# A change to a kernel

A Trainium2 kernel in raw Bass. Each change is traced through the code before it is run; then its result is given, and at the end why.

## The inputs

From the reference program:

~~~python
D_MODEL = 1024
BATCH = 1
SEQ = 256
DEPTH = 2
N_EVEN = (DEPTH + 1) // 2
N_ODD = DEPTH // 2
D_FF = 2816
N_MOD = 9
EPS = 1e-6
ATT_HEADS = 4
ATT_QK_DIM = 64
ATT_V_DIM = 2 * ATT_QK_DIM
QK_COLS = ATT_HEADS * 2 * ATT_QK_DIM
ATT_WIDTH = ATT_HEADS * ATT_V_DIM
Q_BLOCK = 128
POOL_WINDOWS = (2, 4, 8, 16)
POOL_GROUPS = len(POOL_WINDOWS)
POOL_WIDTH = D_MODEL // 2
POOL_GROUP_DIM = POOL_WIDTH // POOL_GROUPS
AB_IN_WIDTH = 2 * QK_COLS + ATT_WIDTH + POOL_WIDTH
MIX_WIDTH = ATT_WIDTH + POOL_WIDTH
CONV_WIDTH = D_MODEL
CONV_K = 3
DN_HEADS = 4
DN_HEAD_DIM = 128
DN_KEY_DIM = DN_HEADS * DN_HEAD_DIM
DN_VAL_DIM = DN_HEADS * DN_HEAD_DIM
DN_CONV = 4
DN_CHUNK = 64
CV_CHANNELS = 512
CV_KERNEL = 31
MLA_HEADS = 4
MLA_Q_LORA = 384
MLA_KV_LORA = 256
MLA_NOPE = 128
MLA_ROPE = 64
MLA_V = 128
ATTN_BLOCK = 128
ROPE_THETA = 10000.0
N_BRANCHES = 3
DEEPNORM_ALPHA = (2 * DEPTH) ** 0.25
DEEPNORM_BETA = (8 * DEPTH) ** -0.25
NORM_EPS = 1e-5
D_IN = sum(IN_SIZES)
def setup_inputs(seed=0):
    out = dict(first_inputs(seed))
    for name, value in second_inputs(seed + 1).items():
        if name != "x":
            out[name + "_2"] = value
    return out
def setup_inputs(seed=0):
    import zlib
    import numpy as np
    out = dict(_drawn_inputs(seed))
    spreads = {}
    factors = {'qk_norm_g': 3.956,
     'lambda_q1': 8.0,
     'lambda_q2': 2.885,
     'subln_g': 2.708,
     'b_gate_2': 8.0,
     'dn_a_log_2': 4.011,
     'dn_dt_bias_2': 3.927,
     'dn_norm_w_2': 8.0,
     'cv_glu_b_2': 8.0,
     'cv_dw_b_2': 8.0,
     'cv_ln_g_2': 8.0,
     'cv_ln_b_2': 8.0,
     'cv_b_pw2_2': 8.0,
     'mla_q_norm_w_2': 8.0,
     'mla_w_uq_2': 2.761,
     'mla_kv_norm_w_2': 8.0}
    for name, (base, spread) in spreads.items():
        noise = np.random.default_rng([zlib.crc32(name.encode()), seed]).standard_normal(out[name].shape)
        drawn = base * np.exp(spread * noise) if base else spread * noise
        out[name] = jnp.asarray(drawn.astype(out[name].dtype))
    for name, factor in factors.items():
        out[name] = (out[name] * factor).astype(out[name].dtype)
    return out
~~~

## The kernel

This version passes the check below. Parts that the changes do not touch are left out, as marked.

~~~python
import math
from contextlib import ExitStack
import concourse.bass as bass
from concourse import mybir
F32 = mybir.dt.float32
F32R = mybir.dt.float32r
BF16 = mybir.dt.bfloat16
I32 = mybir.dt.int32
ALU = mybir.AluOpType
ACT = mybir.ActivationFunctionType
AX = mybir.AxisListType.X
ds = bass.ds
P = 128
T = 256
TT = T // P
D = 1024
KT = D // P
DFF = 2816
PAIRS = DFF // 256
RAW_RING, HI_RING = 5, 4
LEAD = 1
CH = 2048
HEADS = 4
# ... lines 24 to 30 left out
FFN_CH = 2 + 3 * (PAIRS - 1)
# ... lines 32 to 39 left out
EARLY = 4
# ... lines 41 to 45 left out
GATES = 3
MIX_MEM = 12288
def block_kernel(nc, a, out):
    keep = ExitStack()
    with keep:
        def sb(name, shape, dt=F32):
            return keep.enter_context(nc.sbuf_tensor(name, shape, dt))
        def sem(name):
            return keep.enter_context(nc.semaphore(name))
# ... lines 55 to 68 left out
        ident = sb("ident", [P, P])
        ones = sb("ones", [P, P])
# ... lines 71 to 108 left out
        def flat(t):
            names = " ".join(f"d{i}" for i in range(len(t.shape) - 1))
            return t[:].rearrange(f"p {names} -> p ({names})") if len(t.shape) > 2 else t[:]
# ... lines 112 to 120 left out
        ada_acc = carve(6, D)
        gate_row = carve(GATES, D)
        ada_raw = [flat(spare), flat(probs), flat(out_sb)] + [gate_row[:, i, :] for i in range(GATES)]
        inv_count = carve(4, T)
        pool_w = carve(4, P)
        vpad = carve(2, T + 2)
        a_rows = carve(P, parts=85)
        b_rows = carve(2, P, parts=72)
        a_cols = carve(85)
        b_cols = carve(2, 72)
        c_act = carve(KT)
        mod = carve(18, KT)
        norm_col = carve(6, KT)
# ... lines 134 to 157 left out
        xn = shaped(flat(diag), (TT, D))
# ... lines 159 to 195 left out
        par = flat(out_sb)
        rows1, rows2, rows3 = par[0:58, 576:704], par[0:48, 704:832], par[0:124, 832:960]
        kr_ab = weights[0:KR_AB, :]
        raw_d, d_hi, d_lo = flat(work), flat(y_hi), flat(y_lo)
        level_tmp = weights[:, 0:P]
        count_b = weights[:, P:P + 1].bitcast(I32)
        turns = shaped(mix_mem[:, 5 * D:5 * D + 4 * T], (4, T))
        pos_i, angle, turns_f, rope_k = turns[:, 0, :].bitcast(I32), turns[:, 1, :], turns[:, 2, :], turns[:, 3, :].bitcast(I32)
        ps = keep.enter_context(nc.psum_tensor("ps", [P, 8, 512], F32))
        landed = [sem(f"landed{i}") for i in range(RAW_RING)]
        hi_ready = sem("hi_ready")
        lo_ready = sem("lo_ready")
        chunk_used = sem("chunk_used")
# ... lines 209 to 214 stand in the diff
        gate_in = sem("gate_in")
        gate_mm = sem("gate_mm")
        gate_added = sem("gate_added")
# ... lines 218 to 226 left out
        c_ready = sem("c_ready")
# ... lines 228 to 234 left out
        w_ready = sem("w_ready")
        x_hi_ready = sem("x_hi_ready")
        x_lo_ready = sem("x_lo_ready")
# ... lines 238 to 241 left out
        gu_ready = sem("gu_ready")
# ... lines 243 to 247 left out
        lo_half = sem("lo_half")
# ... lines 249 to 332 left out
        A_FFN = (0, FFN_CH + A0_CH, 2 * FFN_CH + A0_CH, 3 * FFN_CH + A0_CH + A1_CH)
# ... lines 334 to 370 left out
        def landing(grp, u):
            if grp == 0:
                return u % ADA_SLOTS, u // ADA_SLOTS + 1
            if grp == 1:
                slot = (0, 1, 2, 6, 7)[u % 5]
                return slot, u // 5 + (4 if slot < 3 else 1)
            n = GROUPS[grp][2] - GROUPS[2][2] + u
            return n % 3, n // 3 + 14
# ... lines 379 to 390 left out
        def gu_bank(i, t):
            return EARLY if (i, t) == (1, 0) else t
# ... lines 393 to 400 left out
            return 7 + 3 * l + j
        def call_n(l, j):
# ... lines 403 to 408 stand in the diff
            return l * 11 + (22 + (0, 4, 7)[j] + 2 * t + b + 1)
        def mod_group(n):
            return (0, 1, 1, 2, 3, 3)[n]
# ... lines 412 to 425 left out
        @block.sync
        def _(sp):
# ... lines 428 to 434 stand in the diff
                n = src.shape[-1]
                dst = raw[s][:, 0:kt * n].rearrange("p (k n) -> p k n", k=kt)
                if kt > 1:
                    sp.dma_start(dst[:, kt // 2:kt, :], src[:, kt // 2:kt, :]).then_inc(landed[s], 16)
                    sp.dma_start(dst[:, 0:kt // 2, :], src[:, 0:kt // 2, :]).then_inc(landed[s], 16)
                else:
                    sp.dma_start(dst[:, :, 0:n // 2], src[:, :, 0:n // 2]).then_inc(landed[s], 16)
                    sp.dma_start(dst[:, :, n // 2:n], src[:, :, n // 2:n]).then_inc(landed[s], 16)
                at.n += 1
            def load_gu(wg, wu, start, half, wait=True):
                s = slot_free(wait)
                dst = raw[s][:].rearrange("p (k n) -> p k n", k=4)
                ks = slice(4 * half, 4 * half + 4)
                sp.dma_start(dst[:, :, 0:256], cols_of(wg, start)[:, ks, :]).then_inc(landed[s], 16)
                sp.dma_start(dst[:, :, 256:512], cols_of(wu, start)[:, ks, :]).then_inc(landed[s], 16)
                at.n += 1
            def cols_of(w, start, n=256):
# ... lines 452 to 470 stand in the diff
                dst = raw_d.rearrange("p (k n) -> p k n", k=2)
                sp.dma_start(dst[:, 0:1, :], src[:, 0:1, :]).then_inc(d_landed, 16)
                sp.dma_start(dst[:, 1:2, :], src[:, 1:2, :]).then_inc(d_landed, 16)
                if gains:
                    ln_gains(*gains)
                pair(PAIRS - 2)
            def ln_gains(l, j):
                for i, part in enumerate("gb"):
                    sp.dma_start(gain_shift[:, i, :], bc(a[f"ln{j + 1}_{part}_2"][l:l + 1, :], (P, D)))\
# ... lines 480 to 501 left out
            def load_kr_ab(w):
                s = slot_free(True)
                dst = raw[s][:, 0:KT * KR_AB].rearrange("p (k n) -> p k n", k=KT)
                sp.dma_start(dst[:, :, 0:64], cols_of(w, C_KR, 64)).then_inc(landed[s], 16)
                sp.dma_start(dst[:, :, 64:KR_AB], cols_of(w, C_AB, 8)).then_inc(landed[s], 16)
# ... lines 507 to 513 left out
                    (53, 77, a["conv_w"].rearrange("o j (t p) -> (o j t) p", p=P))]
            for lo_, hi_, src in rows:
                sp.dma_start(a_rows[lo_:hi_, :], src).then_inc(params_in, 16)
# ... lines 517 to 526 stand in the diff
            mix_a1()
            ffn_a(1, 1, 5)
            assert at.n == A_CHUNKS
            ffn_start(a["ffn1_w_gate_2"][0], a["ffn1_w_up_2"][0])
            for l in range(2):
                ffn_rest(lay("ffn1_w_gate_2", l), lay("ffn1_w_up_2", l), lay("ffn1_w_down_2", l), 3 * l + 6, (l, 0))
                w_in = lay("w_in_2", l)
                for half in range(2):
                    load(cols_of(w_in, C_GATE, 512)[:, 4 * half:4 * half + 4, :], 4)
                for j in range(8):
                    if j == 3:
                        load_kr_ab(w_in)
                    load(cols_of(w_in, 256 * j), KT)
# ... lines 540 to 552 left out
                sp.wait_ge(s_mm, l + 1)
# ... lines 554 to 559 left out
                sp.wait_ge(o_mm, l + 1)
# ... lines 561 to 566 left out
                sp.wait_ge(y_lo_ready, call_y(l, 4))
# ... lines 568 to 577 left out
            for t in range(TT):
                for half in range(2):
                    cols = slice(512 * half, 512 * half + 512)
                    sp.wait_ge(h_ready, at_half(border_b(1, 2), t, half))
                    sp.dma_start(out[0, t * P:(t + 1) * P, cols], xt[:, t, cols]).then_inc(stored, 16)
            sp.wait_ge(stored, 32 * TT)
        @block.gpsimd
        def _(pool):
# ... lines 586 to 592 left out
            def ada_unit(m, k, slot):
                l, m = divmod(m, 9)
                w = a["w_ada"][l].rearrange("(k p) n -> p k n", p=P)
                pool.dma_start(ada_raw[slot].rearrange("p (o n) -> p o n", o=1), w[:, k:k + 1, D * m:D * m + D])\
                    .then_inc(ada_landed[slot], 16)
# ... lines 598 to 606 left out
            g.memset(ident[:], 0.0)
# ... lines 608 to 612 left out
            select(ident[:], ALU.not_equal, 1.0, 0, [[-1, P]], 1)
            select(cmask, ALU.is_ge, NEG, 0, [[-1, P]], 1)
            select(half_sel[:, 0:1], ALU.is_ge, 0.0, QK_DIM - 1, [[0, 1]], -1)
            select(half_sel[:, 1:2], ALU.is_ge, 0.0, -QK_DIM, [[0, 1]], 1)
            pool.drain().then_inc(const_ready, 1)
# ... lines 618 to 624 stand in the diff
                for j in range(2):
                    pool.dma_start(qk_gain[64 * half:64 * half + 64, j:j + 1],
                                   a["qk_norm_g"][0, j, :].rearrange("(p o) -> p o", o=1)).then_inc(params2_in, 16)
# ... lines 628 to 632 left out
            def gate_bias(n, l, m):
                pool.dma_start(gate_row[:, n % GATES, :], bc(a["b_ada"][l:l + 1, D * m:D * m + D], (P, D)))\
                    .then_inc(gate_in, 16)
            def ada_group(grp):
                m0, width, unit0 = GROUPS[grp]
                pool.wait_ge(ada_used, unit0)
# ... lines 639 to 646 left out
                for u in range(KT * width):
                    if grp == 1 and u == 3:
                        pool.wait_ge(xt_done, at_half(0, 1, 1))
                    if u >= LANDINGS[grp]:
                        pool.wait_ge(ada_used, unit0 + u - LANDINGS[grp] + 1)
# ... lines 652 to 720 left out
            for l in range(2):
                pool.wait_ge(h_ready, at_half(3 * l + 6, 1, 1))
# ... lines 723 to 760 left out
        def _(pe):
            at = Place()
            def take(j=0):
                pe.wait_ge(lo_ready, at.n + j + 1)
                return (at.n + j) % HI_RING, (at.n + j) % RAW_RING
            def used(last):
                last.then_inc(chunk_used, 1)
                at.n += 1
            def split_mm(dst, wh, wl, vh, vl, start, stop_):
                pe.matmul(dst, wh, vh, start=start, stop=False, skip_group_check=True)
                pe.matmul(dst, wh, vl, start=False, stop=False, skip_group_check=True)
                return pe.matmul(dst, wl, vh, start=False, stop=stop_, skip_group_check=True)
            def cols_chunk(bank, vh, vl, kt=KT, n=256, waits=None, order=None, first=0, ms=None):
                s = take()
# ... lines 775 to 782 left out
                        last = split_mm(dst, h[:, k, m * P:m * P + P], lw[:, k, m * P:m * P + P],
                                        vh[:, first + k, :], vl[:, first + k, :], i == 0, i == kt - 1)
# ... lines 785 to 791 stand in the diff
                    for i in range(4):
                        k = 4 * half + i
                        last = pe.transpose(ps[:, 4 + 2 * t + half, i * P:i * P + P], src[:, t, k * P:k * P + P], ident[:])
                    last.then_inc(xt_done, 1)
            def gate_up(s, half, t, bank=None, ks=range(4)):
                dst = ps[:, t if bank is None else bank, :]
                h = w_hi[s[0]][:].rearrange("p (k n) -> p k n", k=4)
                lw = w_lo[s[1]][:].rearrange("p (k n) -> p k n", k=4)
                xs = slice(t * P, t * P + P)
                for i in ks:
                    k = 4 * half + i
                    last = split_mm(dst, x_hi[:, k, xs], x_lo[:, k, xs], h[:, i, :], lw[:, i, :],
                                    k == 0, k == KT - 1)
                return last
# ... lines 806 to 825 left out
            def turn_hid(tiles):
                for t in tiles:
                    for k in range(2):
                        at_ = (2 * t + k) * P
                        last = pe.transpose(ps[:, 2, at_:at_ + P], hid[:, at_:at_ + P], ident[:])
                last.then_inc(hid_turned, 1)
            def gate_sum(grp, n):
                j = gate_blocks(grp)[n // 2]
                if n == 0:
                    pe.wait_ge(ada_used, GROUPS[grp][2] + KT * len(gate_blocks(grp)))
                else:
                    pe.wait_ge(gate_added, gates_before(grp) + n)
                pe.matmul(ps[:, 3, :], ones[:], ada_acc[:, j, 512 * (n % 2):512 * (n % 2) + 512], start=True, stop=True)\
                    .then_inc(gate_mm, 1)
            def mod_cols(grp):
                n = 32 * len(col_blocks(grp))
                pe.wait_ge(gate_added, gates_before(grp + 1))
# ... lines 843 to 848 stand in the diff
                def gates(n):
                    if grp is not None and n < 2 * len(gate_blocks(grp)):
                        gate_sum(grp, n)
                def rows(s, half, bank, col):
                    h = w_hi[s[0]][:].rearrange("p (k n) -> p k n", k=4)
                    lw = w_lo[s[1]][:].rearrange("p (k n) -> p k n", k=4)
                    both = ps[:, bank, :].rearrange("p (a n) -> p a n", a=2)
                    for i in range(4):
                        k = 4 * half + i
                        pe.matmul(both, h[:, i, col:col + P], x_both[:, :, k, :], start=(k == 0), stop=False,
                                  skip_group_check=True)
                        last = pe.matmul(ps[:, bank, T:2 * T], lw[:, i, col:col + P], x_hi[:, k, :], start=False,
                                         stop=(k == KT - 1), skip_group_check=True)
                    return last
                def row_pair(i):
# ... lines 864 to 871 left out
                    if turned_before:
                        turn_hid((0, 1))
                        rows(s, 0, g1, P)
                        s2 = take(1)
                        rows(s2, 1, g0, 0)
                        rows(s2, 1, u0, T).then_inc(gu_ready, 1)
# ... lines 878 to 881 left out
                    else:
# ... lines 883 to 887 left out
                        rows(s, 1, u0, T).then_inc(gu_ready, 1)
# ... lines 889 to 894 left out
                def pair(i, with_gates=False):
# ... lines 896 to 902 left out
                    used(gate_up(s, 0, 1))
                    if with_gates:
                        gates(0)
                    if not by_rows(f, i - 1):
                        turn_hid((0, 1))
                    s = take()
                    gate_up(s, 1, 0).then_inc(gu_ready, 1)
                    used(gate_up(s, 1, 1))
                    if with_gates:
                        gates(1)
                    s = take()
                    pe.wait_ge(hid_lo_ready, f * 12 + i)
                    down(*rows_in(s), 0)
# ... lines 916 to 948 stand in the diff
                made(1, 0)
                used(down(*rows_in(s), 0, True))
                alike = PAIRS - 1 if grp is None else PAIRS - 2
                for i in range(2, alike):
                    pair(i)
                if grp is not None:
                    pair(PAIRS - 2, with_gates=True)
                n = PAIRS - 1
                sa = take()
                made(n - 1, 0)
                gate_up(sa, 0, 0)
                made(n - 1, 1)
                turn_hid((0, 1))
                sb_ = take(1)
                gate_up(sb_, 1, 0).then_inc(gu_ready, 1)
# ... lines 964 to 1007 left out
            def attention(item0, heads, score, v_tiles, first=None, fill=None, last_turn=None):
# ... lines 1009 to 1018 left out
                def turn(it):
# ... lines 1020 to 1038 left out
                for it in range(8):
                    if it == 7 and last_turn:
                        last_turn()
                    turn(it)
# ... lines 1043 to 1047 left out
            pe.wait_ge(const_ready, 1)
            pe.wait_ge(const_dve, 1)
            pe.wait_ge(params_in, 6 * 16)
# ... lines 1051 to 1068 stand in the diff
                lw = w_lo[s[1]][:].rearrange("p (k n) -> p k n", k=4)
                xs = slice(t * P, t * P + P)
                for i in parts:
# ... lines 1072 to 1075 left out
            def mix_a0():
                slots = [take()]
                x_ready(1, 0, 0)
                by_tokens(slots[0], 0, 0, 0)
                slots.append(take(1))
                x_ready(1, 0, 1)
# ... lines 1082 to 1086 left out
                pe.wait_ge(mod_ready, mod_group(1) + 1)
                pe.matmul(ps[:, 3, 400:402], ones[0:64, :], lam_prod[:], start=True, stop=True).then_inc(lam_mm, 1)
# ... lines 1089 to 1133 left out
                def pool_sums():
# ... lines 1135 to 1137 left out
                    for i in range(4):
                        dst = ps[:, 4 + i // 2, T * (i % 2):T * (i % 2) + T]
                        pe.matmul(dst, u_tok[:, 0, i * P:i * P + P], band0[:, i, :], start=True, stop=False,
                                  skip_group_check=True)
# ... lines 1142 to 1178 left out
                s1, s2 = out_slots[1], take(1)
# ... lines 1180 to 1182 left out
                s3 = take(2)
                out_rows(s3, (2, 3), 0, final=True).then_inc(acc_ready, 1)
# ... lines 1185 to 1190 left out
            def mix_a1():
                s0 = take()
                x_ready(4, 0, 0)
                by_tokens(s0, 0, 0, 0)
                s1 = take(1)
# ... lines 1196 to 1198 left out
                s2 = take(2)
# ... lines 1200 to 1205 left out
                s3 = take()
                by_tokens(s3, 4, 0, 1)
                used(by_tokens(s3, 4, 1, 3))
                def turn(j):
# ... lines 1210 to 1228 left out
                s0 = take()
# ... lines 1230 to 1249 left out
            def mix_b(l):
# ... lines 1251 to 1263 left out
                s0 = take()
                x_ready(c, 0, 0)
                by_tokens(s0, 0, 0, 3)
                s1 = take(1)
# ... lines 1268 to 1275 left out
                def gates_turned(pair):
                    for m in range(2):
                        for t in range(TT):
                            at_ = (2 * pair + m) * P
# ... lines 1280 to 1354 left out
                def solve_mm(s, bank, i, lhs, rhs, keep_sum):
                    at_ = (i % 4) * P
                    if s == 1:
                        return pe.matmul(ps[:, bank, at_:at_ + P], lhs[:, i, :], rhs[:, i, :], start=not keep_sum, stop=True,
                                         skip_group_check=True)
# ... lines 1360 to 1369 left out
                for h in range(2):
                    pe.matmul(ps[:, 2 + h, :], ident[:], emat[:, 4 * h:4 * h + 4, :], start=True, stop=True,
                              skip_group_check=True)
                pe.wait_ge(tok_done, l + 1)
                for h in range(2):
                    for i, cs in half(h):
                        last = pe.matmul(ps[:, 6 + h, cs], emat[:, i, :], ident[:], start=(i % 4 == 0), stop=True,
                                         skip_group_check=True)
# ... lines 1378 to 1499 left out
                def score(h, j, b, dst):
                    pe.matmul(dst, q_nope[:, h, P * b:P * b + P], k_nope[:, h, 0:P * (b + 1)], start=True, stop=False,
                              skip_group_check=True)
                    pe.matmul(dst, q_rope[:, h // 2, P * b:P * b + P], k_halves[:, h % 2, 0:P * (b + 1)], start=False, stop=False,
                              skip_group_check=True)
# ... lines 1505 to 1544 left out
            for l in range(2):
                def turn_params():
# ... lines 1547 to 1549 left out
                    pe.transpose(ps[:, 3, 128:176], rows2[:], ident[0:48, 0:48]).then_inc(lay_turned, 1)
# ... lines 1551 to 1553 left out
                ffn(l * 2 + 5, border_b(l, 1), xt, xt, last=l == 1)
        @block.scalar
        def _(act):
# ... lines 1557 to 1559 left out
            def convert():
                chunk_here()
                round_of(slice(0, chunk_cols(at.n))).then_inc(hi_ready, 1)
                at.n += 1
# ... lines 1564 to 1570 stand in the diff
                chunk_here()
                round_of(slice(0, chunk_cols(at.n) // 2))
            def second_half():
                n = chunk_cols(at.n)
                round_of(slice(n // 2, n)).then_inc(hi_ready, 1)
                at.n += 1
            def ahead(n):
                while at.n < min(n + lead[0], ALL_CHUNKS):
                    convert()
            def chunk_done(n):
                act.wait_ge(chunk_used, n + 1)
            def squared(c, t):
                dst = flat(spare) if (c, t) == (2, 0) else x_work[:, t, :]
                for half in range(2):
                    if c:
                        act.wait_ge(x_new, at_half(c - 1, t, half))
                    cols = slice(512 * half, 512 * half + 512)
                    f(dst[:, cols], xt[:, t, cols], ACT.Square, scale=1.0 / math.sqrt(D),
                      accum_out=sq_sum[:, t, half:half + 1]).then_inc(squares, 1)
            def normed(c, t):
                act.wait_ge(rstd_ready, 2 * c + t + 1)
                for half in range(2):
                    cols = slice(512 * half, 512 * half + 512)
# ... lines 1594 to 1602 stand in the diff
                        last = f(x_fm[:, t, k, :], turned_x(t, half)[:, i, :], ACT.Identity,
                                 bias=mod[:, 3 * c, k:k + 1], scale=norm_col[:, c, k:k + 1])
                    last.then_inc(w_ready, 1)
            def rounded_x(c, t):
                for half in range(2):
                    act.wait_ge(xt_done, at_half(c, t, half))
                    f(x_hi[:, 4 * half:4 * half + 4, t * P:t * P + P], turned_x(t, half), ACT.Copy).then_inc(x_hi_ready, 1)
            def ffn(f_no, b, back, front=None, back_next=None):
                def row_copies(i, t):
                    ts = slice(t * T, t * T + T)
                    g_bank, u_bank = row_banks(t)
                    if t == 0:
                        act.wait_ge(gu_ready, f_no * PAIRS + (i + 1))
                        act.wait_ge(hid_made, f_no * (2 * PAIRS) + 2 * i)
                        act.wait_ge(hid_lo_ready, f_no * 12 + i)
# ... lines 1618 to 1620 left out
                    f(hid[:, ts], ps[:, u_bank, 0:T], ACT.Copy).then_inc(row_copied, 1)
                def silu(i, t, n):
                    if by_rows(f_no, i):
# ... lines 1624 to 1626 left out
                        act.wait_ge(gate_summed, 2 * row_pairs(f_no, i) + (t + 1))
                        f(silu_g[:, t * T:t * T + T], silu_g[:, t * T:t * T + T], ACT.Silu).then_inc(gate_read, 1)
                        return
                    if t == 0:
                        act.wait_ge(gu_ready, f_no * PAIRS + (i + 1))
# ... lines 1632 to 1634 left out
                def hid_rounded(count, tiles):
                    if by_rows(f_no, count - 1):
                        act.wait_ge(hid_made, f_no * (2 * PAIRS) + 2 * count)
# ... lines 1638 to 1641 left out
                    act.wait_ge(hid_turned, turns(f_no, count))
# ... lines 1643 to 1669 left out
                act.wait_ge(d_landed, f_no * 32 + 32)
# ... lines 1671 to 1691 left out
            f(c_act[:], a_cols[:, 77:85], ACT.Silu).then_inc(c_ready, 1)
# ... lines 1693 to 1718 left out
            def y_round(count0, made, src, pair):
                act.wait_ge(y_made, made)
                f(y_hi[:, 2 * pair:2 * pair + 2, :], src[:, 2 * pair:2 * pair + 2, :], ACT.Copy)\
                    .then_inc(y_hi_ready, 1)
            def mix_a0(b):
# ... lines 1724 to 1729 left out
                for j in range(4):
                    ahead(b + j + 6)
                    chunk_done(b + j + 3)
                    src = ps[:, j % 2, :].rearrange("p (k n) -> p k n", k=2)
                    f(qk[:, 2 * j:2 * j + 2, :], src, ACT.Copy)
                    f(work[:, 2 * j:2 * j + 2, :], src, ACT.Square).then_inc(evac, 1)
# ... lines 1736 to 1740 left out
                def pool_out(i):
                    act.wait_ge(pool_mm, i // 2 + 1)
                    src = pooled_at(i)
                    col = a_cols[:, 49 + i:50 + i]
                    f(work[:, 4 + i, :], src, ACT.Copy, scale=col)
                    return f(y_hi[:, 4 + i, :], src, ACT.Copy, scale=col)
                def heads_out(t):
                    act.wait_ge(at_out, 4 * t + 4)
                    src = ps[:, t, :].rearrange("p (h n) -> p h n", h=HEADS)
                    f(heads_by_half[:, t, :, :], src, ACT.Copy)
                    f(work[:, 0:4, t * P:t * P + P], src, ACT.Square).then_inc(hd_sq, 1)
                def heads_round(t):
                    act.wait_ge(y_made, t + 1)
                    ts = slice(t * P, t * P + P)
                    f(y_hi[:, 0:4, ts], work[:, 0:4, ts], ACT.Copy).then_inc(y_hi_ready, 1)
# ... lines 1756 to 1784 left out
                    ahead(n + 5)
                    y_round(4, 2 + j + 1, work, j)
            def norm_front(c):
# ... lines 1788 to 1794 stand in the diff
                ahead(e + 4)
                squared(c, 0)
                first_half()
                normed(c, 0)
                second_half()
                modulated(c, 0)
# ... lines 1801 to 1804 left out
            for t in range(TT):
                squared(0, t)
# ... lines 1807 to 1814 stand in the diff
            mixer_end(A_MIX[0] + 8, 2)
            a_ffn(1, 2)
            a_ffn(2, 3)
            modulated(4, 1)
# ... lines 1819 to 1822 left out
            def mix_b(l):
# ... lines 1824 to 1837 left out
                def gate_out(g):
# ... lines 1839 to 1845 left out
                    src = ps[:, 3 if g % 2 == 0 else 7, :] if br == 2 else bank(g)
# ... lines 1847 to 1967 left out
                for i in range(2):
                    src = ps[:, i, :].rearrange("p (k n) -> p k n", k=2)
                    f(work[:, 4 + 2 * i:6 + 2 * i, :], src, ACT.Copy)
                    f(y_hi[:, 4 + 2 * i:6 + 2 * i, :], src, ACT.Copy).then_inc(y_hi_ready, 1)
# ... lines 1972 to 1993 left out
        def _(dve):
# ... lines 1995 to 1997 left out
            def convert():
                dve.wait_ge(hi_ready, at.n + 1)
                rest_of(slice(0, chunk_cols(at.n))).then_inc(lo_ready, 1)
# ... lines 2001 to 2005 left out
            def first_half(told=False):
                if at.n < ALL_CHUNKS:
                    dve.wait_ge(hi_ready, at.n + 1)
                    last = rest_of(slice(0, chunk_cols(at.n) // 2))
                    if told:
                        last.then_inc(lo_half, 1)
            def second_half():
# ... lines 2013 to 2015 left out
                rest_of(slice(n // 2, n)).then_inc(lo_ready, 1)
                at.n += 1
            def ahead(n):
                while at.n < min(n + lead[0], ALL_CHUNKS):
                    convert()
            def chunk_done(n):
                dve.wait_ge(chunk_used, n + 1)
# ... lines 2023 to 2032 left out
            def mean_scales():
                v.scalar_tensor_tensor(out=rstd[:, 2:4], in0=small[:, 2:4], scalar=-1.0, in1=rstd[:, 0:2],
# ... lines 2035 to 2041 stand in the diff
                lo_of(x_lo[:, ks, ts], x_fm[:, t, ks, :], x_hi[:, ks, ts]).then_inc(x_lo_ready, 1)
            def x_lo_a(c, t, halves=(0, 1)):
                for half in halves:
                    x_hi_half(c, t, half)
                    dve.drain()
                    x_lo_half(t, half)
            def x_lo_b(c, t):
                ts = slice(t * P, t * P + P)
                for half in range(2):
                    ks = slice(4 * half, 4 * half + 4)
                    dve.wait_ge(x_hi_ready, at_half(c - 6, t, half))
                    lo_of(x_lo[:, ks, ts], ps[:, 4 + 2 * t + half, :].rearrange("p (k n) -> p k n", k=4), x_hi[:, ks, ts])\
                        .then_inc(x_lo_ready, 1)
# ... lines 2055 to 2064 left out
            def square_moment(c, t):
                dve.wait_ge(squares, at_half(c, t, 1))
                v.tensor_scalar(n_moment[:, t:t + 1], sq_sum[:, t, 0:1], sq_sum[:, t, 1:2], A_EPS, ALU.add, ALU.add)\
                    .then_inc(moments, 1)
# ... lines 2069 to 2094 left out
            def ada_unit(grp, u):
                j, k = ordered_blocks(grp)[u // KT], u % KT
                slot, turn = landing(grp, u)
                dve.wait_ge(ada_landed[slot], turn * 16)
                ck = c_act[:, k:k + 1]
                if k == 0:
                    v.tensor_scalar(ada_acc[:, j, :], ada_raw[slot], ck, None, ALU.mult).then_inc(ada_used, 1)
                else:
                    v.scalar_tensor_tensor(out=ada_acc[:, j, :], in0=ada_raw[slot], scalar=ck,
                                           in1=ada_acc[:, j, :], op0=ALU.mult, op1=ALU.add).then_inc(ada_used, 1)
# ... lines 2105 to 2133 left out
            def mod_finish(grp):
# ... lines 2135 to 2149 left out
                dve.drain().then_inc(mod_ready, 1)
            def ffn(f_no, b, back, border, grp=None, params=None):
                def row_sums(i, t):
                    ts = slice(t * T, t * T + T)
                    g_bank, u_bank = row_banks(t)
                    dve.wait_ge(row_copied, 2 * row_pairs(f_no, i) + (t + 1))
                    v.tensor_tensor(silu_g[:, ts], silu_g[:, ts], ps[:, g_bank, T:2 * T], ALU.add).then_inc(gate_summed, 1)
                    v.tensor_tensor(hid[:, ts], hid[:, ts], ps[:, u_bank, T:2 * T], ALU.add)
                def row_made(i, t):
                    ts = slice(t * T, t * T + T)
                    dve.wait_ge(gate_read, f_no * (2 * PAIRS) + (i * 2 + (t + 1)))
# ... lines 2161 to 2163 left out
                def made(i, t):
                    if by_rows(f_no, i):
                        if t == 0:
                            row_sums(i, 0)
                            row_sums(i, 1)
                            row_made(i, 0)
                        else:
                            row_made(i, 1)
                        return
                    if by_rows(f_no, i - 1):
                        dve.drain()
                    dve.wait_ge(gate_read, f_no * (2 * PAIRS) + (i * 2 + (t + 1)))
                    ts = slice(t * T, t * T + T)
                    v.scalar_tensor_tensor(out=hid[:, ts], in0=silu_g[:, ts], scalar=0.5, in1=ps[:, gu_bank(i, t), T:2 * T],
                                           op0=ALU.mult, op1=ALU.mult).then_inc(hid_made, 1)
                def hid_rest(count, tiles):
                    dve.wait_ge(hid_hi_ready, f_no * 12 + count)
# ... lines 2181 to 2228 left out
                else:
# ... lines 2230 to 2232 left out
                    late = 2 if grp == 1 else 0
# ... lines 2234 to 2243 left out
                dve.wait_ge(d_hi_ready, f_no + 1)
# ... lines 2245 to 2307 left out
            v.memset(ones[:], 1.0)
            v.memset(vpad[:], 0.0)
            dve.drain().then_inc(const_dve, 1)
            dve.wait_ge(rows_turned, 1)
            v.tensor_copy(a_cols[:], ps[:, 0, 0:85])
            v.tensor_copy(b_cols[:, 0, :], ps[:, 0, 128:200])
# ... lines 2314 to 2334 stand in the diff
                v.tensor_copy(cmask_b[:], cmask)
                v.tensor_copy(count_f, count_i[:])
# ... lines 2337 to 2345 left out
                v.tensor_scalar(sub_gain[:], a_cols[:, 48:49], 1.0 - LAM_INIT, None, ALU.mult)
# ... lines 2347 to 2375 left out
            def mixer_end(e, c, rows=None, rest=None):
# ... lines 2377 to 2383 left out
                x_lo_a(c, 0, (0,))
                def products(half):
                    if half:
                        x_lo_a(c, 0, (1,))
# ... lines 2388 to 2391 left out
                border_rest(c)
            def a_ffn(f_no, c, grp):
# ... lines 2394 to 2400 stand in the diff
                def root_spread(call):
                    head_scales(call, 4 + call, 16, 1.0 / QK_DIM, A_EPS)
# ... lines 2403 to 2432 left out
                def heads_rest(t):
                    ts = slice(t * P, t * P + P)
                    dve.wait_ge(y_hi_ready, t + 3)
                    lo_of(y_lo[:, 0:4, ts], work[:, 0:4, ts], y_hi[:, 0:4, ts]).then_inc(y_lo_ready, 1)
# ... lines 2437 to 2474 left out
            def mix_a1(b):
                ahead(b + 5)
                for j in range(4):
# ... lines 2478 to 2484 left out
                    for tap in range(3):
                        for i in range(2):
                            t = 2 * j + i
                            col = a_cols[:, 53 + 8 * tap + t:54 + 8 * tap + t]
# ... lines 2489 to 2512 left out
            def mix_b(l):
# ... lines 2514 to 2636 left out
                v.tensor_tensor(emat[:], bmat[:], bc(ident[:].unsqueeze(1), (P, 8, P)), ALU.add).then_inc(e_first, 1)
# ... lines 2638 to 2641 left out
                for c in range(2):
                    col = gl[:, 8, 4:8] if c == 0 else gl[:, 7, 0:4]
# ... lines 2644 to 2752 left out
                for m in range(KT):
                    src = ps[:, (7, 3, 4, 5)[m // 2], T * (m % 2):T * (m % 2) + T]
# ... lines 2755 to 2791 left out
            for l in range(2):
# ... lines 2793 to 2799 left out
                def ln_border(l, j):
                    def border(made, rest, n):
                        ahead(n + 1)
                        centred_x(call_n(l, j), 0, lambda half: dve.wait_ge(acc_ready, acc_count_b(l, j, 0, half)), made)
# ... lines 2804 to 2839 left out
~~~

## The check

Each version is built for the chip and then run in the instruction-level simulator with its race detector on. The run must end, and the outputs must be finite and agree with the reference within bounds. A version can fail by a data race, a semaphore race, a deadlock, NaN or inf, wrong values, a read of memory that it has not written, or a refusal by the build. The simulator fills memory that was never written with NaN and refuses most reads of bytes that still belong to an earlier tile. The race detector takes semaphore waits and drains, with what follows from them, as order. Queue order serves between TensorE's matmuls and transposes, except in the row-tile case below; on another engine it does not order a compute instruction's write after an earlier compute instruction's read, whatever the distance. It also counts as data races, when nothing orders them, two engines on one PSUM bank and 32-partition quadrant, reads included; two matmuls from different row tiles of one tiling mode into one bank and quadrant; and two Pool instructions in which different Q7 cores both read or both write the same 16 partitions, the cores being counted from each operand's start partition. A wait on an engine's compute instruction covers its earlier compute instructions. Most reads of SBUF or PSUM bytes last written under another tensor's name are refused, padding included.

## Change 1, to the kernel above

~~~diff
--- before.py
+++ after.py
@@ -209,6 +209,7 @@
         ada_landed = [sem(f"ada_landed{i}") for i in range(ADA_PLACES)]
         ada_used = sem("ada_used")
         cols_summed = sem("cols_summed")
+        first_half_mod = sem("first_half_mod")
         ada_reduced = sem("ada_reduced")
         mod_cols_mm = sem("mod_cols_mm")
         mod_ready = sem("mod_ready")
@@ -403,6 +404,11 @@
             return 6 + 3 * l + j
         def at_half(c, t, half):
             return 4 * c + (2 * t + half + 1)
+        def x_at(c, t, half):
+            return 2 * half + t + 1 if c == 0 else at_half(c, t, half)
+        ADA_BY_DVE = 12
+        def freed(n):
+            return 3 if n == 1 else n + 1
         def acc_count(c, t, b):
             return (0, 0, 4, 7, 11, 15, 18)[c] + (2 * t + b + 1)
         def acc_count_b(l, j, t, b):
@@ -428,7 +434,7 @@
             at = Place()
             def slot_free(wait):
                 if wait and at.n >= RAW_RING:
-                    sp.wait_ge(chunk_used, at.n - RAW_RING + 1)
+                    sp.wait_ge(chunk_used, freed(at.n - RAW_RING))
                 return at.raw_slot()
             def load(src, kt, wait=True):
                 s = slot_free(wait)
@@ -452,19 +458,21 @@
                 return w.rearrange("(k p) n -> p k n", p=P)[:, :, start:start + n]
             def rows_of(w, i):
                 return w.rearrange("(f k p) n -> p f k n", p=P, k=2)[:, i, :, :]
-            def ffn_start(wg, wu, late=False):
-                if late:
-                    sp.wait_ge(ada_used, 10)
+            def ffn_start(wg, wu):
                 load_gu(wg, wu, 0, 0)
-                if late:
-                    sp.wait_ge(ada_used, 16)
                 load_gu(wg, wu, 0, 1)
             def ffn_rest(wg, wu, wd, c, gains=None):
                 def pair(i):
                     load_gu(wg, wu, i * 256 + 256, 0)
                     load_gu(wg, wu, i * 256 + 256, 1)
                     load(rows_of(wd, i), 2)
-                for i in range(PAIRS - 2):
+                if c == 0:
+                    for u, (start, half) in ((2, (0, 0)), (7, (256, 0)), (10, (0, 1)), (11, (256, 1))):
+                        slot, turn = landing(0, u)
+                        sp.wait_ge(ada_landed[slot], turn * 16)
+                        load_gu(wg, wu, start, half)
+                    load(rows_of(wd, 0), 2)
+                for i in range(1 if c == 0 else 0, PAIRS - 2):
                     pair(i)
                 sp.wait_ge(x_lo_ready, at_half(c, 1, 1))
                 src = rows_of(wd, PAIRS - 1)
@@ -517,10 +525,11 @@
             sp.dma_start(b_rows[:, :, :], a["b_ada"].rearrange("l (r p) -> r l p", p=P)).then_inc(params_in, 16)
             for t in range(TT):
                 sp.dma_start(xt[:, t, :], a["x"][0, t * P:(t + 1) * P, :]).then_inc(x_in, 16)
-            def ffn_a(l, i, c, late=False):
-                ffn_start(a["ffn_wg"][l, i], a["ffn_wu"][l, i], late)
+            def ffn_a(l, i, c):
+                if c:
+                    ffn_start(a["ffn_wg"][l, i], a["ffn_wu"][l, i])
                 ffn_rest(a["ffn_wg"][l, i], a["ffn_wu"][l, i], a["ffn_wd"][l, i], c)
-            ffn_a(0, 0, 0, True)
+            ffn_a(0, 0, 0)
             mix_a0()
             ffn_a(0, 1, 2)
             ffn_a(1, 0, 3)
@@ -618,7 +627,10 @@
             for u in range(2 * KT):
                 if u >= ADA_SLOTS:
                     pool.wait_ge(ada_used, u - ADA_SLOTS + 1)
-                ada_unit(u // KT, u % KT, landing(0, u)[0])
+                slot, half, k = landing(0, u)[0], u // KT, u % KT
+                both = a["w_ada"][0].rearrange("(k p) n -> p k n", p=P)[:, k, 0:2 * D].rearrange("p (m n) -> p m n", m=2)
+                pool.dma_start(ada_raw[slot].rearrange("p (m n) -> p m n", m=2), both[:, :, 512 * half:512 * half + 512])\
+                    .then_inc(ada_landed[slot], 16)
                 if u == 10:
                     norm_power(0)
             for half in range(2):
@@ -785,7 +797,7 @@
                 if not ms or ms[-1] == n // P - 1:
                     used(last)
             def x_ready(c, t, half):
-                pe.wait_ge(x_lo_ready, at_half(c, t, half))
+                pe.wait_ge(x_lo_ready, x_at(c, t, half))
             def turn_x(c, t, src):
                 for half in range(2):
                     pe.wait_ge(h_ready, at_half(c, t, half))
@@ -843,6 +855,34 @@
                 pe.wait_ge(ada_reduced, grp)
                 pe.matmul(ps[:, 3, 0:n], quads[:], ada_red[:, 0:n // 32, :], start=True, stop=True)\
                     .then_inc(mod_cols_mm, 1)
+            def entry(f, c, src, made):
+                s0 = take()
+                x_ready(c, 0, 0)
+                gate_up(s0, 0, 0)
+                s1 = take(1)
+                x_ready(c, 0, 1)
+                gate_up(s1, 1, 0).then_inc(gu_ready, 1)
+                turn_x(c, 1, src)
+                if f > 4:
+                    s2 = (at.n + 2) % HI_RING, (at.n + 2) % RAW_RING
+                    pe.wait_ge(lo_half, f - 4)
+                    gate_up(s2, 0, 0, EARLY, (0, 1))
+                    pe.wait_ge(lo_ready, at.n + 3)
+                    gate_up(s2, 0, 0, EARLY, (2, 3))
+                else:
+                    s2 = take(2)
+                    gate_up(s2, 0, 0, EARLY)
+                x_ready(c, 1, 0)
+                used(gate_up(s0, 0, 1))
+                x_ready(c, 1, 1)
+                used(gate_up(s1, 1, 1))
+                s3 = take(1)
+                gate_up(s3, 1, 0, EARLY).then_inc(gu_ready, 1)
+                made(0, 0)
+                made(0, 1)
+                turn_hid((0, 1))
+                used(gate_up(s2, 0, 1))
+                used(gate_up(s3, 1, 1))
             def ffn(f, c, src, src_next, grp=None, params=None, last=False):
                 def made(i, t):
                     pe.wait_ge(hid_made, f * (2 * PAIRS) + (i * 2 + (t + 1)))
@@ -916,33 +956,33 @@
                     used(down(*rows_in(s), 1))
                     if with_gates:
                         gates(2)
-                s0 = take()
-                x_ready(c, 0, 0)
-                gate_up(s0, 0, 0)
-                s1 = take(1)
-                x_ready(c, 0, 1)
-                gate_up(s1, 1, 0).then_inc(gu_ready, 1)
-                turn_x(c, 1, src)
-                if f > 4:
-                    s2 = (at.n + 2) % HI_RING, (at.n + 2) % RAW_RING
-                    pe.wait_ge(lo_half, f - 4)
-                    gate_up(s2, 0, 0, EARLY, (0, 1))
-                    pe.wait_ge(lo_ready, at.n + 3)
-                    gate_up(s2, 0, 0, EARLY, (2, 3))
+                if f == 0:
+                    s0 = take()
+                    x_ready(0, 0, 0)
+                    gate_up(s0, 0, 0)
+                    first_unit(13)
+                    x_ready(0, 1, 0)
+                    used(gate_up(s0, 0, 1))
+                    first_unit(14)
+                    first_unit(15)
+                    first_sums(1)
+                    s2 = take()
+                    gate_up(s2, 0, 0, EARLY)
+                    s1 = take(1)
+                    x_ready(0, 0, 1)
+                    gate_up(s1, 1, 0).then_inc(gu_ready, 1)
+                    x_ready(0, 1, 1)
+                    gate_up(s1, 1, 1).then_inc(chunk_used, 1)
+                    s3 = take(2)
+                    gate_up(s3, 1, 0, EARLY).then_inc(gu_ready, 1)
+                    made(0, 0)
+                    made(0, 1)
+                    turn_hid((0, 1))
+                    gate_up(s2, 0, 1).then_inc(chunk_used, 1)
+                    gate_up(s3, 1, 1).then_inc(chunk_used, 1)
+                    at.n += 3
                 else:
-                    s2 = take(2)
-                    gate_up(s2, 0, 0, EARLY)
-                x_ready(c, 1, 0)
-                used(gate_up(s0, 0, 1))
-                x_ready(c, 1, 1)
-                used(gate_up(s1, 1, 1))
-                s3 = take(1)
-                gate_up(s3, 1, 0, EARLY).then_inc(gu_ready, 1)
-                made(0, 0)
-                made(0, 1)
-                turn_hid((0, 1))
-                used(gate_up(s2, 0, 1))
-                used(gate_up(s3, 1, 1))
+                    entry(f, c, src, made)
                 s = take()
                 pe.wait_ge(hid_lo_ready, f * 12 + 1)
                 down(*rows_in(s), 1, True)
@@ -1051,18 +1091,34 @@
             pe.transpose(ps[:, 0, 0:85], a_rows[:], ident[0:85, 0:85])
             pe.transpose(ps[:, 0, 128:200], b_rows[:, 0, :], ident[0:72, 0:72])
             pe.transpose(ps[:, 0, 256:328], b_rows[:, 1, :], ident[0:72, 0:72]).then_inc(rows_turned, 1)
-            def first_sums(m):
-                pe.wait_ge(ada_used, KT * m + KT)
-                for t in range(KT):
-                    last = pe.matmul(ps[:, 2, KT * m + t:KT * m + t + 1], ada_acc[:, m, t * P:t * P + P], ones[:, 0:1],
-                                     start=(m == 0 and t == 0), stop=True, skip_group_check=True)
+            def first_sums(half):
+                pe.wait_ge(ada_used, KT if half == 0 else ADA_BY_DVE)
+                for m in range(2):
+                    for t in range(4):
+                        col = KT * m + 4 * half + t
+                        at_ = 512 * m + t * P
+                        last = pe.matmul(ps[:, 2 + half, col:col + 1], ada_acc[:, half, at_:at_ + P], ones[:, 0:1],
+                                         start=(half == 0 and m == 0 and t == 0), stop=True, skip_group_check=True)
                 last.then_inc(cols_summed, 1)
+            def first_unit(u):
+                slot, turn = landing(0, u)
+                k = u % KT
+                pe.wait_ge(ada_landed[slot], turn * 16)
+                if u == 15:
+                    pe.wait_ge(ada_used, ADA_BY_DVE)
+                for m in range(2):
+                    for t in range(4):
+                        col = KT * m + 4 + t
+                        at_ = 512 * m + t * P
+                        last = pe.matmul(ps[:, 3, col:col + 1], ada_raw[slot][:, at_:at_ + P], c_act[:, k:k + 1],
+                                         start=(u == ADA_BY_DVE and m == 0 and t == 0), stop=False, skip_group_check=True)
+                if u == 15:
+                    last.then_inc(ada_used, 16 - ADA_BY_DVE)
+            pe.wait_ge(c_ready, 1)
             first_sums(0)
             turn_x(0, 0, xn)
-            pe.wait_ge(ada_used, KT + 4)
-            for _ in range(6):
-                pe.matmul(ps[:, 3, :], ident[:], flat(vpad)[:, 0:512], start=True, stop=True)
-            first_sums(1)
+            turn_x(0, 1, xn)
+            first_unit(12)
             ffn(0, 0, xn, xn, 1)
             def by_tokens(s, first_k, t, bank, parts=range(4)):
                 h = w_hi[s[0]][:].rearrange("p (k n) -> p k n", k=4)
@@ -1564,7 +1620,7 @@
             def chunk_here():
                 act.wait_ge(landed[at.raw_slot()], 32 * (at.n // RAW_RING + 1))
                 if at.n >= HI_RING:
-                    act.wait_ge(chunk_used, at.n - HI_RING + 1)
+                    act.wait_ge(chunk_used, freed(at.n - HI_RING))
             def round_of(cols):
                 return f(w_hi[at.hi_slot()][:, cols], raw[at.raw_slot()][:, cols], ACT.Copy)
             def first_half():
@@ -1594,9 +1650,12 @@
                     f(xn[:, t, cols], xt[:, t, cols], ACT.Copy, scale=n_rstd[:, t:t + 1]).then_inc(h_ready, 1)
             def turned_x(t, half):
                 return ps[:, 4 + 2 * t + half, :].rearrange("p (k n) -> p k n", k=4)
-            def modulated(c, t):
-                act.wait_ge(mod_ready, mod_group(c) + 1)
-                for half in range(2):
+            def modulated(c, t, halves=(0, 1)):
+                if halves == (0,):
+                    act.wait_ge(first_half_mod, 1)
+                else:
+                    act.wait_ge(mod_ready, mod_group(c) + 1)
+                for half in halves:
                     act.wait_ge(xt_done, at_half(c, t, half))
                     for i in range(4):
                         k = 4 * half + i
@@ -1788,7 +1847,8 @@
                 return lambda t: squared(c, t), lambda t: normed(c, t)
             def a_ffn(f_no, c):
                 if c < 5:
-                    ffn(f_no, A_FFN[f_no], lambda: modulated(c, 1), norm_front(c + 1), lambda: modulated(c + 1, 0))
+                    ffn(f_no, A_FFN[f_no], (lambda: modulated(c, 1)) if c else (lambda: None), norm_front(c + 1),
+                        lambda: modulated(c + 1, 0))
                 else:
                     ffn(f_no, A_FFN[f_no], lambda: modulated(c, 1), None, lambda: rounded_x(c + 1, 0))
             def mixer_end(e, c):
@@ -1807,8 +1867,12 @@
             normed(0, 0)
             normed(0, 1)
             ahead(1)
-            modulated(0, 0)
+            modulated(0, 0, (0,))
+            modulated(0, 1, (0,))
             ahead(2)
+            modulated(0, 0, (1,))
+            ahead(3)
+            modulated(0, 1, (1,))
             a_ffn(0, 0)
             modulated(1, 1)
             mix_a0(A_MIX[0])
@@ -2035,7 +2099,7 @@
                                        op0=ALU.mult, op1=ALU.mult).then_inc(hd_scale, 1)
             def x_hi_half(c, t, half):
                 ks, ts = slice(4 * half, 4 * half + 4), slice(t * P, t * P + P)
-                dve.wait_ge(w_ready, at_half(c, t, half))
+                dve.wait_ge(w_ready, x_at(c, t, half))
                 v.tensor_copy(x_hi[:, ks, ts], x_fm[:, t, ks, :])
             def x_lo_half(t, half):
                 ks, ts = slice(4 * half, 4 * half + 4), slice(t * P, t * P + P)
@@ -2314,21 +2378,33 @@
             v.tensor_copy(b_cols[:, 1, :], ps[:, 0, 256:328])
             dve.drain().then_inc(cols_ready, 1)
             dve.wait_ge(c_ready, 1)
-            for u in range(2 * KT):
-                ada_unit(0, u)
+            def first_steps(units):
+                for u in units:
+                    ada_unit(0, u)
+                    dve.drain()
+                    if u in (3, 4):
+                        square_moment(0, u - 3)
+            def first_cols(half):
+                ts = slice(4 * half, 4 * half + 4)
+                dve.wait_ge(cols_summed, half + 1)
+                v.tensor_tensor(mod[:, 0:2, ts], ps[:, 2 + half, 0:2 * KT].rearrange("p (m t) -> p m t", m=2)[:, :, ts],
+                                b_cols[:, 0, 0:2 * KT].rearrange("p (m t) -> p m t", m=2)[:, :, ts], ALU.add)
                 dve.drain()
-                if u in (3, 4):
-                    square_moment(0, u - 3)
-            dve.wait_ge(cols_summed, 2)
-            v.tensor_tensor(mod[:, 0:2, :].rearrange("p m t -> p (m t)"), ps[:, 2, 0:2 * KT], b_cols[:, 0, 0:2 * KT],
-                            ALU.add)
-            dve.drain()
-            v.scalar_tensor_tensor(out=norm_col[:, 0, :], in0=mod[:, 1, :], scalar=1.0, in1=a_cols[:, 0:8],
-                                   op0=ALU.add, op1=ALU.mult)
-            dve.drain().then_inc(mod_ready, 1)
+                v.scalar_tensor_tensor(out=norm_col[:, 0, ts], in0=mod[:, 1, ts], scalar=1.0, in1=a_cols[:, ts],
+                                       op0=ALU.add, op1=ALU.mult)
+                dve.drain().then_inc(mod_ready if half else first_half_mod, 1)
+            first_steps(range(KT))
             ahead(1)
-            x_lo_a(0, 0)
+            first_cols(0)
+            first_steps((8, 9))
+            x_lo_a(0, 0, (0,))
+            x_lo_a(0, 1, (0,))
+            first_steps((10, 11))
             ahead(2)
+            first_cols(1)
+            ahead(3)
+            x_lo_a(0, 0, (1,))
+            x_lo_a(0, 1, (1,))
             def tables():
                 v.tensor_reduce(quads[:, 0:32], ident[:].rearrange("p (c n) -> p n c", n=32), AX, ALU.add)
                 v.tensor_copy(ident_b[:], ident[:])
@@ -2394,7 +2470,8 @@
                 def back():
                     if f_no == 0:
                         tables()
-                    x_lo_a(c, 1)
+                    else:
+                        x_lo_a(c, 1)
                 ffn(f_no, A_FFN[f_no], back, border_a(c + 1, f_no) if c < 5 else border_6, grp)
             a_ffn(0, 0, 1)
             def mix_a0(b):
~~~

### Trace

1. The hunks in order.
- New semaphore `first_half_mod`; helpers `x_at`, `ADA_BY_DVE = 12`, `freed`.
- Sync: `slot_free` waits `freed(...)`. The first four weight chunks load as (0,h0), (256,h0), (0,h1), (256,h1), gated on `ada_landed`.
- Pool: unit u carries a 512-column half of blocks 0 and 1.
- PE: `x_ready` uses `x_at`; `entry` is the old code moved; f == 0 gets its own order. `first_sums` goes by half (banks 2, 3), `first_unit` takes units 12-15, and the dummy matmuls go.
- ACT: `freed`, `modulated` by halves, a null back for f 0, `ahead(3)`.
- DVE: `x_at`, `first_steps`, `first_cols`, reordered x splits, and a back that only runs `tables()`.

2. Unit contents. `both[:, :, 512*half:...]` is [128, 2, 512], as is the slot view. After units 0-7, `ada_acc[:, 0]` holds shift columns 0-511, then scale columns 0-511. `first_sums(0)` reads `512*m + t*P` into column `8*m + t`, which is the matching output. For half 1 the columns are 4-7 and 12-15 in bank 3. `first_cols(1)` slices those from `ps[:, 3, 0:16]`. The unwritten columns 0-3 and 8-11 are never read.

3. Is the bank 3 accumulation sound? Only u=12, m=0, t=0 has `start=True`. The PSUM page of the Trainium skill says this clears the bank's bits; a later write overwrites where the bit is clear and adds where it is set. The other seven columns of u=12 overwrite, units 13-15 add, and `first_sums(1)` has start False for half 1 and adds the DVE part (k=0..3). PE covers k=4..7 with `c_act[:, k:k+1]`, after `pe.wait_ge(c_ready, 1)`. All eight k are counted once. Between u=12 and u=13 only bank 0 is written; bank 1 precedes unit 14.

4. Landing slots. By `landing(0, u)`, units 12-15 use slots 0-3 on turn 3. Unit 12 is issued at `ada_used` 7, unit 15 at 10, so the previous reader (units 6-9 on DVE) is done. Each `first_unit` waits 48. Group 1 starts at `ada_used` 16, reached only after the last matmul of unit 15 adds 4, which covers PE's reads of slots 0-3.

5. Can the +4 race on `ada_used`? PE waits 12 first, so all DVE increments to 12 precede it. DVE's next `ada_unit` follows `first_cols(1)`, which waits `cols_summed` 2, issued by PE after unit 15. Pool's waits in this loop stop at 10. No printed wait falls between. The amount 4 is an engine increment; the skill's overview speaks of 1 for compute and 16 for DMA. `then_inc` takes a number here, and no printed line refuses 4. A small doubt about the build remains.

6. Semaphore numbers for x. ACT makes (t0,h0), (t1,h0), (t0,h1), (t1,h1); `x_at` gives 1, 2, 3, 4. DVE splits in the same order. `xt_done` keeps `at_half`: `turn_x(0,0)` gives 1, 2 and `turn_x(0,1)` gives 3, 4. ACT waits 1, 3, 2, 4, each correct. Sync's `x_lo_ready` at 4 is all of x in both orders. Any unseen wait at 2 or 3 cannot be judged.

7. Modulation halves. Half 0 waits `first_half_mod`, incremented by the drain after both half-0 writes. ACT then reads k 0-3 while DVE writes k 4-7 of `mod` and `norm_col`: disjoint bytes. `mod_ready` still reaches 1 once, before half 1.

8. Chunk order. Chunk 0 is pair 0 half 0; 1 is pair 1 half 0; 2 is pair 0 half 1; 3 is pair 1 half 1; 4 is wd 0. PE takes s0=0, then `at.n`=1: s2=`take()`=1, s1=`take(1)`=2, s3=`take(2)`=3. The halves passed are 0, 0, 1, 1. At the end `at.n`=4, and the next take is chunk 4. The sync loop resumes at `pair(1)`. All agree.

9. Does `freed` match? `chunk_used` becomes 1 for chunk 0, 2 for chunk 2, 3 for chunk 1, 4 for chunk 3. Raw chunk 6 and hi chunk 5 replace chunk 1 and wait 3; chunk 7 or 6 replaces chunk 2 and waits 3, one more than required. Chunk 8 or 7 waits 4. The count 2 still marks the end of pair 0, t=1, and 4 the end of pair 1, t=1, as in `entry`.

10. Can the later release hang? Count 3 now comes after `made(0,1)` and `turn_hid`, both needing silu of pair 0. Count 2 was enough for chunk 5 before, without silu. If ACT converted chunk 5 before silu(0,1), it would hang. Those `ahead` calls in `ffn` are left out. Chunk 4 is what `down` of pair 0 needs, and it needs only count 1, so nothing printed asks for chunk 5 that early.

11. Start-up cycle check. DVE units 0-7 need Pool's loads, `c_ready` and, in `square_moment` after u=3 and 4, ACT's `squares`. ACT's norms need `norm_power(0)` after unit 10, issued at `ada_used` 5 with moments from u=3,4. Chunk 0 needs unit 2, chunk 1 unit 7, chunk 2 unit 10, chunk 3 unit 11; Pool issues 11 at 6. DVE `ahead(1)` meets ACT `ahead(1)`, then `first_cols(0)` meets `first_sums(0)` at 8. ACT's half-0 x follows, DVE steps 8, 9 let Pool issue unit 15, and x halves reach `x_lo_ready` 2. PE does unit 13, t=1 of s0, then 14 and 15. Unit 15 needs `ada_used` 12, from DVE steps 10, 11, before `first_cols(1)`. PE asks for chunk 1 only after `cols_summed` 2; DVE `ahead(2)` precedes its own wait. DVE `ahead(3)` meets ACT `ahead(3)`, placed after (t0,h1), whose `mod_ready` is already given. No cycle.

12. PSUM conflicts. The early gate_up writes bank 4 while ACT may read bank 5 or 7. Bank 4 held (t0,h0); PE passed `x_lo_ready` 1, which follows ACT's `w_ready` 1, so the read is over. DVE reads bank 2 while PE writes 3 to 7; `turn_hid` writes bank 2 after `made(0,0)`, later on DVE. DVE's read of bank 3 precedes its x half 1, on which PE's later stages wait. Bank 1 is rewritten for pair 1 after `made(0,1)`. These close.

13. The removed matmuls read only zeros from `vpad` and wrote bank 3, which nobody read. The removed `ada_used` 10 and 16 load gates guarded pace: chunks 0 and 1 go to ring slots in first use.

14. Weighing: the riskiest new access is the bank 4 write over the turned x, closed by `pe.wait_ge(x_lo_ready, x_at(c, t, half))`. Next comes the later release of chunk 1, closed at the printed ends by `freed(1) = 3`. No printed line yields a fault, so the forecast is a pass; the remaining risk lies in the left-out `ahead` calls of `ffn`.

Verdict before the run: it passes the check (chance of passing: 77 in 100).

### Result

The version passed the check. It also gave the right result on a Trainium2 chip.

## Why change 1 passed

A near version failed with a semaphore race:

~~~text
SemaphoreRace: PE (I-2102) waits for semaphore $116 ada_used >= 12, which can be met by DVE (I-18849) (incremented it to 11), DVE (I-18852) (incremented it to 12) and also by PE (I-2100) (incremented it to 16): on hardware the wait may pass after either.
~~~

From that version to this one:

~~~diff
--- before.py
+++ after.py
@@ -1105,4 +1105,6 @@
                 k = u % KT
                 pe.wait_ge(ada_landed[slot], turn * 16)
+                if u == 15:
+                    pe.wait_ge(ada_used, ADA_BY_DVE)
                 for m in range(2):
                     for t in range(4):
@@ -1112,5 +1114,4 @@
                                          start=(u == ADA_BY_DVE and m == 0 and t == 0), stop=False, skip_group_check=True)
                 if u == 15:
-                    pe.wait_ge(ada_used, ADA_BY_DVE)
                     last.then_inc(ada_used, 16 - ADA_BY_DVE)
             pe.wait_ge(c_ready, 1)
~~~

The easiest place to break is `ada_used`, which in the first group two engines raise: DVE by one per unit to 12, then PE by `16 - ADA_BY_DVE` = 4. The 4 rides on the last matmul of `first_unit(15)`. It is ordered here because `pe.wait_ge(ada_used, ADA_BY_DVE)` stands before those matmuls: the increment cannot fire until all 12 DVE increments are in. The wait for 12 in `first_sums(1)` is then already met.

The near version has the same wait after the eight matmuls and before `last.then_inc(...)`. That Python line only attaches the increment to a matmul already issued, so the wait held back nothing that carried it. The message shows this: PE I-2102 waits for 12, which DVE I-18849 (to 11) and I-18852 (to 12) can meet, and so can PE I-2100 (to 16). I-2100 is likely the last matmul of unit 15, and I-2102 one of the two waits for 12 that follow it: the misplaced one or the one in `first_sums(1)`. Pool loads unit 15 only once `ada_used` is at 10, so DVE has counted 10 or more by then. An early +4 takes 10 to 14, past 12, so `first_sums(1)` could read `ada_acc` before units 10 and 11 are added (not run as a wrong value). The deciding rule is that an increment which a wait does not count, but which could meet the wait in place of increments that it counts, must be ordered after that wait or after the increments that the wait counts; the +4 in the message is ordered after neither. The skill's PSUM page adds that an increment attached to an engine instruction fires at its completion.

The trace in hindsight. The forecast was right. Step 5 decided it: "PE waits 12 first, so all DVE increments to 12 precede it". It does not mention the later wait for 12 in `first_sums(1)`, which the same line covers. Recounted: Pool's last wait is 15 - 6 + 1 = 10, `freed` gives 1, 3, 3, 4 for chunks 0 to 3, and ACT's `xt_done` waits are 1, 3, 2, 4. The result settles step 5's doubt whether the build takes an increment of 4, and for the simulated run step 10's doubt about a hang through left-out `ahead` calls. Steps 4, 6 and 10 rest partly on left-out lines; step 13's purpose for the removed gates is a guess.

To carry over. When a second engine takes over part of a semaphore's count, check that the instruction that carries the new increment is ordered after each wait for the first engine's count, or after the increments which that wait counts. Where a wait for the first engine's total is to give this order, it must be issued before that instruction, not merely before the `then_inc` call in the source.
